# A change to a kernel

A Trainium2 kernel in Tile. Each change is traced through the code before it is run; then its result is given, and at the end why.

## The inputs

From the reference program:

~~~python
D_MODEL = 1024
BATCH = 1
SEQ = 1024
DEPTH = 1
DEC_BATCH = 8
DEC_SEQ = 1
PAST_LEN = 8192
PAGE_SIZE = 128
GLA_HEADS = 4
GLA_DK = D_MODEL // 2 // GLA_HEADS
GLA_DV = D_MODEL // GLA_HEADS
GLA_KEY_WIDTH = GLA_HEADS * GLA_DK
GLA_VAL_WIDTH = GLA_HEADS * GLA_DV
GATE_RANK = 16
GATE_TAU = 16.0
CHUNK = 64
POOL_WINDOWS = (2, 4, 8, 16)
POOL_GROUPS = 4
POOL_WIDTH = D_MODEL
POOL_GROUP_DIM = POOL_WIDTH // POOL_GROUPS
POOL_HIST = max(POOL_WINDOWS) - 1
N_MEM = 256
XA_HEADS = 4
XA_HEAD_DIM = D_MODEL // XA_HEADS
XA_WIDTH = XA_HEADS * XA_HEAD_DIM
N_BRANCH = 3
BRANCH_WIDTH = D_MODEL
EPS = 1e-6
SPLITS = (GLA_KEY_WIDTH, GLA_KEY_WIDTH, GLA_VAL_WIDTH, GLA_VAL_WIDTH, GATE_RANK,
          POOL_WIDTH, POOL_WIDTH, XA_WIDTH, XA_WIDTH, N_BRANCH * D_MODEL)
N_IN = sum(SPLITS)
kernel_name = 'gla_pool_xattn_hybrid_step'
_drawn_inputs = setup_inputs
def setup_inputs(seed: int = 0) -> dict:
    key = jax.random.key(seed)
    ks = jax.random.split(key, 24)
    f32 = jnp.float32
    nrm = lambda kk, shape, scale: jax.random.normal(kk, shape, f32) * scale
    return {
        'x_prompt': nrm(ks[0], (BATCH, SEQ, D_MODEL), 1.0),
        'x_sample': nrm(ks[1], (DEC_BATCH, DEC_SEQ, D_MODEL), 1.0),
        'mem_prompt': nrm(ks[2], (BATCH, N_MEM, D_MODEL), 1.0),
        'cache_mem_k': nrm(ks[3], (DEPTH, DEC_BATCH, N_MEM, XA_HEADS, XA_HEAD_DIM), 1.0),
        'cache_mem_v': nrm(ks[4], (DEPTH, DEC_BATCH, N_MEM, XA_HEADS, XA_HEAD_DIM), 1.0),
        'state_gla': nrm(ks[5], (DEPTH, DEC_BATCH, GLA_HEADS, GLA_DK, GLA_DV), 1.0),
        'state_pool': nrm(ks[6], (DEPTH, DEC_BATCH, POOL_HIST, POOL_WIDTH), 1.0),
        'w_in': nrm(ks[7], (DEPTH, D_MODEL, N_IN), D_MODEL ** -0.5),
        'w_a2': nrm(ks[8], (DEPTH, GATE_RANK, GLA_KEY_WIDTH), GATE_RANK ** -0.5),
        'b_a': nrm(ks[9], (DEPTH, GLA_KEY_WIDTH), 0.1),
        'gla_gain': 1.0 + nrm(ks[10], (DEPTH, GLA_VAL_WIDTH), 0.1),
        'pool_w': nrm(ks[11], (DEPTH, POOL_GROUPS, POOL_GROUP_DIM, POOL_GROUP_DIM), POOL_GROUP_DIM ** -0.5),
        'pool_scale': 1.0 + nrm(ks[12], (DEPTH, POOL_WIDTH), 0.1),
        'w_mk': nrm(ks[13], (DEPTH, D_MODEL, XA_WIDTH), D_MODEL ** -0.5),
        'w_mv': nrm(ks[14], (DEPTH, D_MODEL, XA_WIDTH), D_MODEL ** -0.5),
        'w_branch': nrm(ks[15], (DEPTH, N_BRANCH, BRANCH_WIDTH, D_MODEL), BRANCH_WIDTH ** -0.5),
        'w_out': nrm(ks[16], (DEPTH, D_MODEL, D_MODEL), D_MODEL ** -0.5),
        'norm_gain': 1.0 + nrm(ks[17], (DEPTH, D_MODEL), 0.1),
        'final_gain': 1.0 + nrm(ks[18], (D_MODEL,), 0.1),
    }
def setup_inputs(seed=0):
    import zlib
    import numpy as np
    out = dict(_drawn_inputs(seed))
    spreads = {}
    factors = {}
    for name, (base, spread) in spreads.items():
        noise = np.random.default_rng([zlib.crc32(name.encode()), seed]).standard_normal(out[name].shape)
        drawn = base * np.exp(spread * noise) if base else spread * noise
        out[name] = __import__('jax').numpy.asarray(drawn.astype(out[name].dtype))
    for name, factor in factors.items():
        out[name] = (out[name] * factor).astype(out[name].dtype)
    return out
~~~

## The kernel

This version passes the check below. Parts that the changes do not touch are left out, as marked.

~~~python
import math
from contextlib import ExitStack
import concourse.bass as bass
import concourse.tile as tile
from concourse import mybir
from concourse.masks import make_identity
from concourse._compat import with_exitstack
F32 = mybir.dt.float32
F32R = mybir.dt.float32r
I32 = mybir.dt.int32
U8 = mybir.dt.uint8
BF16 = mybir.dt.bfloat16
# ... lines 13 to 15 left out
P = 128
D = 1024
T = 1024
NS = 8
TT = T + NS
NK = D // P
NH = 4
DK = 128
DV = 256
NM = 256
EPS = 1e-6
TAU = 16.0
CH = ((0, 384), (384, 384), (768, 264))
HT = TT // 2
QT = HT // 2
CT = 256
GATE = 16
NE = 30
NR = 15
WORK_A, WORK_B = 497.6, 108.0
WINDOWS = (2, 4, 8, 16)
HIST = 15
# ... lines 38 to 44 stand in the diff
                 x_p, x_s, mem, ck, cv, st_gla, st_pool, w_in, w_a2, b_a, gla_gain,
                 pool_w, pool_scale, w_mk, w_mv, w_branch, w_out, norm_gain, final_gain,
                 y_p, y_s, o_mk, o_mv, o_gla_p, o_pool_p, o_gla_s, o_pool_s):
    nc = tc.nc
    x_p, x_s, mem = x_p[0], x_s[:, 0, :], mem[0]
    ck, cv, st_gla, st_pool = ck[0], cv[0], st_gla[0], st_pool[0]
    w_in, w_a2, b_a, gla_gain = w_in[0], w_a2[0], b_a[0], gla_gain[0]
    pool_w, pool_scale, w_mk, w_mv = pool_w[0], pool_scale[0], w_mk[0], w_mv[0]
    w_branch, w_out, norm_gain = w_branch[0], w_out[0], norm_gain[0]
    y_p, y_s = y_p[0], y_s[:, 0, :]
    o_mk, o_mv = (o[0, 0].rearrange("m h d -> m (h d)") for o in (o_mk, o_mv))
    o_gla_p, o_pool_p, o_gla_s, o_pool_s = o_gla_p[0, 0], o_pool_p[0, 0], o_gla_s[0], o_pool_s[0]
    nosync = mybir.DependencyInfo(mybir.DependencyClass.NoSync, mybir.DependencyReason.DATA)
    table = {"load": None, "others": [], "exps": [], "new": []}
    def exp_ln_table():
        load = nc.scalar.add_instruction(mybir.InstLoadActFuncSet(
            act_func_set_id=EXP_LN_SET, name=nc.get_next_instruction_name(), engine=nc.scalar.engine,
            ins=[], outs=[]))
        for i in table["others"]:
            tc.add_manual_dep(load.ins, i.ins.name, nosync, reason="table set")
        table["load"], table["others"] = load, []
    def act(out, x, func, **kw):
        i = nc.scalar.activation(out, x, func, **kw)
        if func in (AF.Sigmoid, AF.Silu):
            table["others"].append(i)
            for e in table["exps"]:
                tc.add_manual_dep(i.ins, e.ins.name, nosync, reason="table set")
        else:
            tc.add_manual_dep(i.ins, table["load"].ins.name, nosync, reason="table set")
            table["new"].append(i)
        return i
# ... lines 76 to 78 left out
    cp = ctx.enter_context(tc.tile_pool(name="cp", bufs=1))
    dr = ctx.enter_context(tc.tile_pool(name="dr", bufs=1, space=bass.MemoryType.DRAM))
    ep = ctx.enter_context(tc.tile_pool(name="ep", bufs=NE))
    wk = ctx.enter_context(tc.tile_pool(name="wk", bufs=1))
    ps = ctx.enter_context(tc.tile_pool(name="ps", bufs=1, space=bass.MemoryType.PSUM))
    ctx.enter_context(tc.manual_schedule(engines={nc.tensor.engine, nc.sync.engine}))
    def PX():
        return ps.tile([P, 512], F32, tag="px", name="px", bufs=6)
    def PZ():
        return ps.tile([P, 512], F32, tag="pz", name="pz", bufs=2)
    def shaped(t, shape):
# ... lines 90 to 93 left out
        elif len(shape) == 3:
            t = t.rearrange("p (a b c) -> p a b c", a=shape[0], b=shape[1])
        return t
    def E(shape, dt=F32, name="e"):
        return shaped(ep.tile([P, EW], dt, tag="e", name=name), shape)
    def R(shape, dt=F32, name="r"):
        return shaped(wk.tile([P, HT], dt, tag="ring", name=name, bufs=NR), shape)
    def V(shape, dt=F32, name="v"):
        return shaped(wk.tile([P, HT], dt, tag="own", name=name, bufs=4), shape)
    def WS(shape, name="ws"):
        return shaped(wk.tile([P, 512], F32, tag="ws", name=name, bufs=2), shape)
    def RAW(name):
        return wk.tile([P, 4, CT], F32, tag="raw", name=name, bufs=3)
    def W2(name, dt=F32R):
        return wk.tile([P, 4, P], dt, tag="w2", name=name, bufs=8)
    def Q(name):
        return wk.tile([P, QT], F32, tag="q", name=name, bufs=5)
    def tiny(w, name="t", bufs=7):
        return wk.tile([P, 16], F32, tag="t", name=name, bufs=bufs)[:, :w]
    ident = cp.tile([P, P], F32, name="ident")
    make_identity(nc, ident)
    smask = cp.tile([P, CT], U8, name="smask")
# ... lines 116 to 122 left out
    rows = R([P], name="rows")
    nc.vector.memset(rows, 0.0)
    def vectors():
        t = PX()
        nc.tensor.transpose(t[:, :32], rows[:32], ident[:32, :32])
        with tc.issue_after(last["r"].ins):
            nc.vector.tensor_copy(vec, t[:, :32])
    ngain, ggain, pscale, bav = vec[:, 0:8], vec[:, 8:16], vec[:, 16:24], vec[:, 24:28]
# ... lines 131 to 135 left out
    for g, w in enumerate(WINDOWS):
# ... lines 137 to 140 left out
    for g, w in enumerate(WINDOWS):
# ... lines 142 to 149 left out
    nc.vector.tensor_reduce(gm[:, 0:2], ident.rearrange("p (j e r) -> p e j r", j=4, e=2), axis=AX.XY, op=ALU.add)
    nc.vector.tensor_tensor(gm[:, 2:3], gm[:, 0:1], gm[:, 1:2], op=ALU.subtract)
    second_copy, copy_sign = gm[:, 1:2], gm[:, 2:3]
    ssq = cp.tile([P, 16], F32, name="ssq")
    nc.vector.memset(ssq, 1.0)
    smp = cp.tile([P, 32 * NS], F32, name="smp")
    brs = [cp.tile([P, NK, NS], F32, name=f"brs{n}") if n != 1 else smp[:, :NK * NS].rearrange("p (k b) -> p k b", k=NK)
           for n in range(3)]
    als = cp.tile([P, NS], F32, name="als")
    als_parts = cp.tile([P, NS], F32R, name="alsp")
    S_XQ, S_Q, S_K, S_V, S_U = 0, 8, 12, 16, 24
    def smp_of(j, n=1):
        return smp[:, NS * j:NS * (j + n)].rearrange("p (a b) -> p a b", a=n)
    def scratch(n, name, shape):
        return [dr.tile(list(shape), F32, name=f"{name}{i}") for i in range(n)]
# ... lines 165 to 171 stand in the diff
    w2_scr = scratch(NH, "w2s", (P, 2, P))
    q_scr, k_scr = (scratch(2, s, PAIR) for s in ("qsc", "ksc"))
    vt_scr = scratch(NH, "vtsc", (T, DV))
    u_scr, xq_raw = (scratch(4, s, PAIR) for s in ("usc", "xqsc"))
    mix_scr = [None if n == 0 else scratch(4, f"mixsc{n}_", (P, 2, T)) for n in range(3)]
    on_scr = scratch(NH, "onsc", (DV // 32, 32, 2, 4, 2, 64))
    m_scr = [scratch(4, f"msc{n}_", PAIR) for n in range(3)]
    br_scr = [scratch(4, f"brsc{n}_", PAIR) for n in range(3)]
    last = {}
    def split(dst_hi, dst_lo, src, scale=None):
        if scale is None:
            last["hi"] = nc.scalar.activation(dst_hi, src, AF.Copy)
            last["lo"] = nc.vector.tensor_tensor(dst_lo, src, dst_hi.bitcast(F32), op=ALU.subtract)
        else:
            nc.scalar.activation(dst_hi, src, AF.Copy, scale=scale)
            nc.vector.scalar_tensor_tensor(dst_lo, src, scale, dst_hi.bitcast(F32), op0=ALU.mult, op1=ALU.subtract)
    def split_r(src, shape, name, scale=None):
        hi, lo = R(shape, F32R, name + "h"), R(shape, F32R, name + "l")
        split(hi, lo, src, scale)
        return hi, lo
    def split_in(x, shape, name, scale=None):
        hi, lo = R(shape, F32R, name + "h"), x.bitcast(F32R)
        split(hi, lo, x, scale)
        return hi, lo
    def mm3(out, lh, ll, rh, rl, start, stop, more=False):
        nc.tensor.matmul(out, lhsT=lh, rhs=rh, start=start, stop=False, skip_group_check=more)
        nc.tensor.matmul(out, lhsT=lh, rhs=rl, start=False, stop=False, skip_group_check=more)
        nc.tensor.matmul(out, lhsT=ll, rhs=rh, start=False, stop=stop, skip_group_check=more)
    def rstd_of(ssq, inv_n, parts=P, more=None):
# ... lines 201 to 204 left out
        if more is None:
            nc.vector.tensor_scalar(v, ssq, inv_n, EPS, op0=ALU.mult, op1=ALU.add)
            act(r, v, AF.Ln)
        else:
            act(r, ssq, AF.Ln, scale=inv_n, bias=more)
            nc.vector.scalar_tensor_tensor(v, ssq, inv_n, more, op0=ALU.mult, op1=ALU.add)
        nc.vector.tensor_scalar(hv, v, -0.5, None, op0=ALU.mult)
        last["rr"] = act(r, r, AF.Exp, scale=-0.5)
        if n == 1:
            nc.vector.scalar_tensor_tensor(q, r, hv, r, op0=ALU.mult, op1=ALU.mult)
        else:
            nc.vector.tensor_tensor(q, r, r, op=ALU.mult)
            nc.vector.tensor_tensor(q, q, hv, op=ALU.mult)
        last["r"] = nc.vector.scalar_tensor_tensor(r, q, 1.5, r, op0=ALU.add, op1=ALU.mult)
        return r
    xs_t = E([D], name="xs")[:NS]
    x_t, memx = [], []
    def load_x(tb):
        x_t.append(E([D], name=f"x{tb}"))
        nc.sync.dma_start(out=x_t[tb], in_=x_p[tb * P:(tb + 1) * P, :])
    wa = R([NK, 32], name="wa")
# ... lines 226 to 228 left out
    ORDER = (2, 1, 0)
    class Pair:
        def __init__(self, src, dst, s0=None, gated=None, turned=False, branch=None):
            self.src, self.dst, self.s0, self.gated, self.raw = src, dst, s0, gated, [None, None]
            self.turned, self.branch = turned, branch
        def load(self, i, queue=nc.sync):
            raw = RAW("raw")
            queue.dma_start(out=raw, in_=self.src.rearrange("(k p) n -> p k n", p=P)[:, 4 * i:4 * i + 4])
            self.raw[i] = raw
        def operands(self):
            lo, hi = self.raw
            a11, a12, a21, a22 = lo[:, :, :P], hi[:, :, :P], lo[:, :, P:], hi[:, :, P:]
            def of(x, y, op, s=None):
                s = wk.tile([P, 4, P], F32, tag="ws", name="ws", bufs=2) if s is None else s
                nc.vector.tensor_tensor(s, x, y, op=op)
                return s
            def parts(src, name):
                h, l = W2(name + "h"), W2(name + "l")
                split(h, l, src)
                return h, l
            yield parts(a11, "a11")
            yield parts(a12, "a12")
            s1 = of(a21, a22, ALU.add)
            s2 = of(s1, a11, ALU.subtract)
            yield parts(s2, "s2")
            yield parts(s1, "s1")
            yield parts(of(a11, a21, ALU.subtract), "s3")
            yield parts(of(a12, s2, ALU.subtract, s2), "s4")
            yield parts(a22, "a22")
    def cols_of(off):
        return w_in[:, off:off + 2 * P]
    pairs = []
    for off, dst, s0, n in ((O_XQ, xq_raw, S_XQ, 4), (O_Q, q_scr, S_Q, 2), (O_K, k_scr, S_K, 2),
                            (O_V, vt_scr, S_V, 4), (O_U, u_scr, S_U, 4)):
        pairs += [Pair(cols_of(off + 2 * P * j), dst[j], s0=s0 + 2 * j, turned=off == O_V)
              for j in range(n)]
    for n in ORDER:
        pairs += [Pair(cols_of(O_M + n * D + 2 * P * j), m_scr[n][j]) for j in range(4)]
    for n, off in ((2, O_XG), (0, O_G), (1, O_PG)):
# ... lines 268 to 274 stand in the diff
    for i in range(NPAIR):
        seq += [(i, j) for j in range(1, 5)]
        if i + 1 < NPAIR:
            seq.append((i + 1, 0))
        seq += [(i, 5), (i, 6)]
    RIGHT = ("11", "21", "t2", "t1", "t3", "22", "t4")
    AHEAD = 3
    FIRST_ON_ACT = 4
    left, prep = {}, {"n": 0}
    def prepare(n):
        while prep["n"] < min(n + 1, len(seq)):
            i, j = seq[prep["n"]]
            p = pairs[i]
# ... lines 288 to 290 left out
            if (i, j) == (0, 1):
                pairs[1].load(0)
            if i + 1 < NPAIR and j in (1, 4) and i + 1 >= FIRST_ON_ACT:
                with tc.issue_after(last["hi"].ins):
                    pairs[i + 1].load(j // 4, nc.scalar)
            elif j == 4 and i + 1 < NPAIR:
                pairs[i + 1].load(1)
            elif j == 6 and i + 2 < FIRST_ON_ACT:
                pairs[i + 2].load(0)
            prep["n"] += 1
    memT, memT_done = [], []
    def mem_transposed():
        for k2 in range(NK // 2):
# ... lines 304 to 308 left out
            memT.append(R([2, NM], name="memT"))
            nc.vector.tensor_copy(memT[k2].rearrange("p j m -> p (j m)"), t)
    def mem_weights(n):
        h, o = divmod(n, 2)
        if n == 0:
            raw = [RAW("wm") for _ in range(2)]
            for i in range(2):
                nc.sync.dma_start(out=raw[i], in_=w_mk[i * 512:(i + 1) * 512, :DV].rearrange("(k p) n -> p k n", p=P))
            return [raw[i // 2][:, 2 * (i % 2):2 * (i % 2) + 2] for i in range(4)]
        raw = [R([2, DV], name="wm") for _ in range(4)]
        for i in range(4):
            nc.sync.dma_start(out=raw[i], in_=(w_mk, w_mv)[o][i * 256:(i + 1) * 256, h * DV:(h + 1) * DV]
                              .rearrange("(k p) n -> p k n", p=P))
        return raw
    def W2S(dt):
        return wk.tile([P, 2, P], dt, tag="w2s", name="w2s", bufs=1)
    gate = {}
    def gate_loads():
        for i in range(2):
            gate["w", i] = wk.tile([P, CT], F32, tag="st", name="w2r", bufs=2).rearrange("p (h n) -> p h n", h=2)
            for j in range(8):
                nc.gpsimd.dma_start(out=gate["w", i][16 * j:16 * j + GATE],
                                    in_=w_a2[:, i * CT:(i + 1) * CT].rearrange("r (h n) -> r h n", h=2))
    def gate_weights():
        for i in range(2):
            w = gate["w", i]
            hi = wk.tile([P, CT], F32R, tag="alc", name="w2h", bufs=2).rearrange("p (h n) -> p h n", h=2)
            split(hi, w.bitcast(F32R), w)
            for j, x in enumerate((hi.bitcast(F32), w)):
                for h in range(2):
                    nc.gpsimd.dma_start(out=w2_scr[2 * i + h][:, j], in_=x[:, h])
    def gate_inputs_load(i):
        for c in range(2):
            gate["al", i, c] = wk.tile([P, CT], F32, tag="st", name="alr", bufs=2)
            nc.sync.dma_start(out=gate["al", i, c], in_=al_scr[i][:, c * CT:(c + 1) * CT])
    def stacked(hi, x):
        nc.scalar.activation(hi, x, AF.Copy, scale=copy_sign)
        nc.gpsimd.tensor_scalar(x, x, second_copy, None, op0=ALU.mult)
        nc.gpsimd.tensor_tensor(hi, hi.bitcast(F32), x, op=ALU.add)
    def gate_inputs(i):
        if i == 0:
            stacked(als_parts, als)
        for c in range(2):
            hi = wk.tile([P, CT], F32R, tag="alc", name="alh", bufs=2)
            stacked(hi, gate["al", i, c])
            nc.gpsimd.dma_start(out=alp_scr[i][:, c * CT:(c + 1) * CT], in_=hi.bitcast(F32))
# ... lines 355 to 370 left out
    def mem_units():
# ... lines 372 to 375 left out
        for n in range(NH):
            h, o = divmod(n, 2)
            raw = loads.pop(0)
# ... lines 379 to 411 left out
        for n, (o, k) in enumerate(steps):
            gate_step(n)
            if k == 0:
                ts = [PZ() for _ in range(2)]
# ... lines 416 to 455 left out
    def quarter_transposed(g, h, on_act):
        for k2 in range(NK // 2):
# ... lines 458 to 465 left out
            c0 = (g % 2) * 256
            dst = h[k2][:, :, c0:c0 + 256]
            if k2 in on_act:
                for j in range(2):
                    with tc.issue_after(last["rr"].ins):
                        nc.scalar.activation(dst[:, j], t[:, j * 256:(j + 1) * 256], AF.Copy,
                                             scale=ngain[:, 2 * k2 + j:2 * k2 + j + 1])
# ... lines 473 to 495 left out
        hi, lo = (E([2, HT], F32R, name=f"o{name}{k}{j}") for j in range(2))
# ... lines 497 to 505 left out
    def operand_split(v, name):
        for x in turn.pop(("x", name)):
            wide = not isinstance(x, list)
            hi = E([2, HT], F32R, name=f"v{name}h")
            lo = x.bitcast(F32R) if wide else E([2, HT], F32R, name=f"v{name}l")
            with tc.issue_after(last["hi"].ins), tc.issue_after(last["lo"].ins):
                for y, h, l in [(x, hi, lo)] if wide else [(x[q], hi[:, q], lo[:, q]) for q in range(2)]:
                    split(h, l, y)
            ops.setdefault((v, name), []).append((hi, lo))
    def difference(x, y, out, name):
        with tc.issue_after(last["lo"].ins):
# ... lines 517 to 519 left out
    def turnover(i, j):
        for at, n in TURNS.items():
            v, step = 1 + list(TURNS).index(at), (i - at, j)
            if step == (-2, 3):
                block_loaded(n, "12", R)
                block_loaded(n, "11", R)
            elif step == (-1, 0):
                block_loaded(n, "22", R)
            elif step == (-2, 6):
                block_loaded(n, "21", V)
            elif step == (-1, 1):
                difference(turn["12"], turn["11"], turn["11"], "t1")
            elif step == (-1, 2):
                difference(turn["22"], turn["12"], turn["12"], "t3")
            elif step == (-1, 3):
                difference(turn["22"], turn["11"], turn["22"], "t2")
            elif step == (-1, 4):
                difference(turn["21"], turn["22"], turn["21"], "t4")
            elif step == (-1, 5):
                operand_loaded(n, "11")
            elif step == (0, 1):
                operand_split(v, "11")
            elif step == (0, 2):
                operand_loaded(n, "21")
            elif step == (0, 3):
                operand_split(v, "t2")
            elif step == (0, 4):
                operand_split(v, "21")
            elif step == (1, 0):
                operand_split(v, "t1")
            elif step == (0, 5):
                operand_split(v, "t3")
            elif step == (0, 6):
                operand_loaded(n, "22")
            elif step == (1, 1):
                operand_split(v, "22")
            elif step == (1, 2):
                operand_split(v, "t4")
    def version(i):
        return pairs[i].branch[0] + 1 if pairs[i].branch else 0
    def product(acc, n, start):
        i, j = seq[n]
        lh, ll = left[i, j]
        for c in range(2):
            for k in range(4):
                hi, lo = ops[version(i), RIGHT[j]][k // 2]
                rh, rl = (x[:, k % 2, c * QT:(c + 1) * QT] for x in (hi, lo))
                mm3(acc[c][:, :QT], lh[:, k, :], ll[:, k, :], rh, rl, start and k == 0, k == 3, not start)
            yield c
    def run_product(n):
        i, j = seq[n]
        p = pairs[i]
        def saved(acc, c, name):
            r = Q(name)
            nc.scalar.activation(r, acc[c][:, :QT], AF.Copy)
            return r
        def piece(t, h, c):
            return t[:, h, c * QT:(c + 1) * QT]
        def diagonal(x, e):
            if e == 0:
                return x[:, 0:16].rearrange("p (a b) -> p a b", b=4)[:, 0:4:3]
            return x[:, 4:12].rearrange("p (a b) -> p a b", b=4)
        def finish(t, e):
            rows = (slice(0, 4, 3), slice(1, 3))[e]
            if p.s0 is not None:
                nc.gpsimd.tensor_copy(diagonal(smp[:, NS * p.s0:], e), t[:, :, 512:HT])
            if p.gated:
                n, g = p.gated
                for i in range(2):
# ... lines 589 to 594 stand in the diff
                    else:
                        nc.vector.tensor_tensor(t[:, i, :512], t[:, i, :512], m, op=ALU.mult)
                ss = diagonal(brs[n].rearrange("p k b -> p (k b)")[:, 2 * NS * g:], e)
                nc.vector.tensor_tensor(t[:, :, 512:HT], t[:, :, 512:HT], ss, op=ALU.mult)
            if p.branch:
                for i, sg in enumerate(p.mix[e]):
                    nc.vector.tensor_tensor(t[:, i], t[:, i], sg, op=ALU.mult)
            if p.turned:
                for i in range(2):
                    ch, hf = divmod((0, 3, 1, 2)[2 * e + i], 2)
                    r = R([512], name="vt")
                    nc.vector.transpose(r, t[:, i, :512])
                    for q in range(4):
                        c0 = ch * P + 32 * q
# ... lines 609 to 615 stand in the diff
        def mixed(e):
            if p.gated:
                n, g = p.gated
                for i in range(2):
                    ch, hf = divmod((0, 3, 1, 2)[2 * e + i], 2)
                    src = (mix_scr[n][g][:, ch, 512 * hf:512 * hf + 512] if n else
                           on_scr[g][4 * ch:4 * ch + 4, :, hf].rearrange("b r q c x -> (b r) (q c x)"))
                    p.mix[e].append(loaded(src, [512], "mix"))
        def factors(e):
            if p.branch:
                o, n, g = p.branch
                for i in range(2):
                    row = (0, 3, 1, 2)[2 * e + i]
                    p.mix[e].append(loaded(m_scr[n][g][:, row], [HT], "sg"))
        def sigmoids(e):
            if p.branch:
                for sg in p.mix[e]:
                    with tc.issue_after(last["hi"].ins):
                        act(sg, sg, AF.Sigmoid)
        if j == 0:
            p.x = [PX() for _ in range(2)]
            p.r1, p.mix = [], ([], [])
            for c in product(p.x, n, True):
                p.r1.append(saved(p.x, c, "r1"))
                yield
        elif j == 1:
            y = [PX() for _ in range(2)]
            p.e1 = E([2, HT], name="c1")
            for c in product(y, n, True):
                nc.vector.tensor_tensor(piece(p.e1, 0, c), y[c][:, :QT], p.r1[c], op=ALU.add)
# ... lines 646 to 648 left out
        elif j == 2:
            p.r2 = []
            factors(0)
            for c in product(p.x, n, False):
                p.r2.append(saved(p.x, c, "r2"))
                yield
        elif j == 3:
            p.z = [PX() for _ in range(2)]
# ... lines 657 to 659 left out
        elif j == 4:
            sigmoids(0)
            for c in product(p.x, n, False):
                r3 = saved(p.x, c, "r3")
                nc.vector.tensor_tensor(piece(p.e1, 1, c), p.z[c][:, :QT], r3, op=ALU.add)
# ... lines 665 to 668 left out
        elif j == 5:
            p.e2 = E([2, HT], name="c2")
            mixed(1)
            factors(1)
            for c in product(p.z, n, False):
                nc.vector.tensor_tensor(piece(p.e2, 0, c), p.z[c][:, :QT], p.r2[c], op=ALU.add)
# ... lines 675 to 677 left out
        else:
            sigmoids(1)
            for c in product(p.x, n, False):
                dst = piece(p.e2, 1, c)
                if p.gated:
                    act(dst, p.x[c][:, :QT], AF.Silu)
                else:
                    nc.scalar.activation(dst, p.x[c][:, :QT], AF.Copy)
# ... lines 686 to 688 left out
    def chunk_of(scr, c):
        return scr[:, c // 2:4:2, (c % 2) * CT:(c % 2 + 1) * CT]
    def mix_chunk(n, h, c):
        return mix_scr[n][h][:, :, c * CT:(c + 1) * CT]
    def loaded(src, shape, name, alloc=None):
        t = (alloc or R)(shape, name=name)
        nc.sync.dma_start(out=t, in_=src)
        return t
# ... lines 697 to 715 left out
    def cross_scores(h, c):
# ... lines 717 to 719 left out
        for j in range(2):
            for i in range(2):
                cs = slice(j * P, (j + 1) * P)
# ... lines 723 to 741 left out
    def cross_values(h, c):
# ... lines 743 to 746 left out
        for i in range(2):
            cs = slice(i * P, (i + 1) * P)
# ... lines 749 to 772 left out
    def cross_sample(h):
        sc = wk.tile([P, 16], F32, tag="sc", name="sc", bufs=2)
        for b in range(NS):
            kcs, qb = cross["kc", h, b // 2]
            kc = kcs[b % 2]
            for a in range(2):
                nc.vector.tensor_tensor_reduce(kc[:, a, :], kc[:, a, :], qb[b % 2],
                                               scale=1.0, scalar=0.0, op0=ALU.mult, op1=ALU.add,
# ... lines 781 to 808 left out
        cs = R([2, DV], name="cs")
# ... lines 810 to 899 left out
        act(z, z, AF.Exp, scale=-1.0)
# ... lines 901 to 912 left out
    def gla_gates(h, c):
# ... lines 914 to 921 left out
        bl = b.rearrange("p (c e t) -> p c e t", e=2, t=64)[:, :, :, 63]
        dec = wk.tile([P, 4], F32, tag="dec", name="dec", bufs=3)
        d2 = dec.rearrange("p (c e) -> p c e", e=2)
        act(d2, bl, AF.Exp, scale=1.0 / TAU)
# ... lines 926 to 934 left out
        act(z, b, AF.Exp, scale=1.0 / TAU, bias=lnq_c)
# ... lines 936 to 939 left out
        act(z, b, AF.Exp, scale=-1.0 / TAU)
# ... lines 941 to 943 left out
        act(z, z, AF.Exp, scale=1.0 / TAU)
        nc.vector.tensor_tensor(k, k, z, op=ALU.mult)
        gla["g", h, c] = kq, kiqi, decp
    def gla_within(h, pr):
        c, cs = pr // 2, slice((pr % 2) * P, (pr % 2 + 1) * P)
        kq, kiqi, _ = gla["g", h, c]
# ... lines 950 to 960 left out
    def gla_recur(h, pr):
        c, cs = pr // 2, slice((pr % 2) * P, (pr % 2 + 1) * P)
        hi, lo = gla["w", h, pr]
        vh, vl = (x[:, pr % 2] for x in gla["vs", h, c])
        _, kiqi, decp = gla["g", h, c]
        st = gla.get(("st", h))
# ... lines 967 to 972 left out
        s2 = wk.tile([P, DV], F32, tag="st", name="st", bufs=2)
# ... lines 974 to 983 left out
        on, sq = gla["o", h, c]
# ... lines 985 to 994 left out
    def gla_out(h, c):
        on, _ = gla["o", h, c]
# ... lines 997 to 1008 left out
    def gla_sample(h):
# ... lines 1010 to 1018 left out
        act(dec, m, AF.Exp, scale=1.0 / TAU)
        nc.vector.tensor_scalar(qm[:, :, 0], smp_of(S_Q + h)[:, 0], DK ** -0.5, None, op0=ALU.mult)
        yield 2
        ks = smp_of(S_K + h)[:, 0]
        def fetch(b0):
            s0 = loaded(st_gla[b0:b0 + 2, h].rearrange("b k v -> k b v"), [2, DV], "s0", V)
            vb = V([2, DV], name="vb")
            nc.sync.dma_start(out=vb, in_=v_scr[h][b0:b0 + 2].partition_broadcast(P))
            return s0, vb
# ... lines 1028 to 1107 left out
    def pool_steps():
        def group_fetch(g):
            raw = loaded(pool_w[g].rearrange("(k p) n -> p k n", p=P), [2, DV], "pwr", V)
# ... lines 1111 to 1114 left out
        for g, w in enumerate(WINDOWS):
            raw, hist = fetched
# ... lines 1117 to 1134 left out
            def rows(c):
                c0 = (c % 2) * CT
                for i in range(2):
                    u = R([HALO + CT], name="u")
                    row = 2 * i + c // 2
# ... lines 1140 to 1168 left out
            def mixed(c):
# ... lines 1170 to 1172 left out
                for i in range(2):
                    cs = slice(i * P, (i + 1) * P)
# ... lines 1175 to 1231 left out
    def emit(n, ahead=AHEAD):
        prepare(n + ahead)
        if seq[n] == (27, 0):
            streams[0].rest()
            other_table()
        elif seq[n] == (36, 0):
            streams[1].rest()
        for _ in run_product(n):
            fill()
    for a in range(2):
        memx.append(E([D], name=f"memx{a}"))
# ... lines 1243 to 1245 left out
    for n, src in ((0, norm_gain), (8, gla_gain), (16, pool_scale), (24, b_a)):
        nc.gpsimd.dma_start(out=rows[n:n + src.shape[0] // P], in_=src.rearrange("(k p) -> k p", p=P))
    small_loads()
    for tb in range(4):
        load_x(tb)
    next(memory)
    pairs[0].load(0)
    for tb in range(4, 8):
        load_x(tb)
    pairs[0].load(1)
# ... lines 1256 to 1268 left out
    ts = PZ()
    for k in range(NK):
        nc.tensor.transpose(ts[:, k * NS:(k + 1) * NS], xs_t[:, k * P:(k + 1) * P], ident[:NS, :NS])
    tss = brs[0].rearrange("p k b -> p (k b)")
    nc.vector.tensor_copy(tss, ts[:, :64])
    sample_columns(tss, 0, hA)
    operand("11", 0, hA[0])
    with tc.issue_after(last["hi"].ins), tc.issue_after(last["lo"].ins):
        prepare(0)
    with tc.issue_after(last["hi"].ins), tc.issue_after(last["lo"].ins):
        operand("11", 1, hA[1])
    next(memory)
    emit(0, 0)
    for k in range(2):
        operand("21", k, hA[k + 2])
    with tc.issue_after(last["hi"].ins), tc.issue_after(last["lo"].ins):
# ... lines 1285 to 1291 left out
    with tc.issue_after(last["al"].ins):
        nc.gpsimd.dma_start(out=o_pool_s[:, 0:HIST - 1, :], in_=st_pool[:, 1:HIST, :])
    emit(1, 0)
# ... lines 1295 to 1299 left out
    for k in range(2):
        nc.vector.tensor_tensor(hA[k], hB[k], hA[k], op=ALU.subtract)
        t2.append(E([2, HT], name="t2"))
# ... lines 1303 to 1305 left out
    next(memory)
    for k in range(2):
        operand("t1", k, hA[k])
    emit(2, 1)
    next(memory)
    for k in range(2):
        nc.vector.tensor_tensor(hB[k], hB[k + 2], hB[k], op=ALU.subtract)
        operand("t3", k, hB[k])
    emit(3, 1)
    next(memory)
    for k in range(2):
        operand("22", k, hB[k + 2])
    emit(4)
# ... lines 1319 to 1417 stand in the diff
        for k in range(4 * g, 4 * g + 4, 2):
            w = E([2, 512], name="wos")
# ... lines 1420 to 1427 stand in the diff
    ORDERS = ((0, 1, 8, 2, 3, 4, 9, 5, 6, 7), (0, 1, 8, 2, 3, 9, 4, 5, 6, 7))
    rows_, sums = {}, {}
    def row_block(t, tb, hf, a, b, ks):
        c0 = (tb // 4) * HT + (tb % 4) * P
        for k in ks:
# ... lines 1433 to 1441 stand in the diff
            m = P if tb < 8 else NS
            if tb >= 8:
# ... lines 1444 to 1450 stand in the diff
                if tb == 8:
                    continue
                tb = 8
            if hf == 0:
                x = (E([D], name="y") if tb < 8 else RAW("ys").rearrange("p a b -> p (a b)"))[:m]
                nc.sync.dma_start(out=x, in_=x_p[tb * P:(tb + 1) * P] if tb < 8 else x_s)
                rows_[tb], sums[tb] = x, smp[:m, 64 + 4 * tb:68 + 4 * tb]
            x, sq = rows_[tb], sums[tb]
            end = hf and tb == 7
            ends = [256, 512] if end else [512]
            if end:
                yl = RAW("yl").rearrange("p a b -> p (a b)")
                nc.vector.tensor_tensor(yl[:, :512], x[:, :512], fg[:, :512], op=ALU.mult)
            n, a = hf, 0
# ... lines 1465 to 1471 stand in the diff
                nc.scalar.activation(t[:m, :b - a], x[:, cs], AF.Square, accum_out=sq[:, n:n + 1])
                if end:
                    nc.vector.tensor_tensor(yl[:, cs], x[:, cs], fg[:, cs], op=ALU.mult)
                    if a == 0:
                        so_far = tiny(1, "sf")
                        nc.vector.tensor_tensor(so_far, sq[:, 0:1], sq[:, 1:2], op=ALU.add)
                        nc.vector.tensor_scalar(so_far, so_far, 1.0 / D, EPS, op0=ALU.mult, op1=ALU.add)
                n, a = n + 1, b
            if hf == 0:
                continue
            dst = y_p[tb * P:(tb + 1) * P] if tb < 8 else y_s
            if end:
                r = rstd_of(sq[:, 2:3], 1.0 / D, more=so_far)
                nc.vector.tensor_scalar(yl[:, :640], yl[:, :640], r, None, op0=ALU.mult)
                nc.sync.dma_start(out=dst[:, :640], in_=yl[:, :640])
                nc.scalar.activation(yl[:, 640:], yl[:, 640:], AF.Copy, scale=r)
                nc.scalar.dma_start(out=dst[:, 640:], in_=yl[:, 640:])
                continue
            nc.vector.tensor_tensor(sq[:, 0:1], sq[:, 0:1], sq[:, 1:2], op=ALU.add)
            r = rstd_of(sq[:, 0:1], 1.0 / D, m)
            for h2 in range(2):
                hs = slice(h2 * 512, (h2 + 1) * 512)
                nc.vector.scalar_tensor_tensor(x[:, hs], x[:, hs], r, fg[:m, hs], op0=ALU.mult, op1=ALU.mult)
                nc.sync.dma_start(out=dst[:, hs], in_=x[:, hs])
_INS = ['x_prompt', 'x_sample', 'mem_prompt', 'cache_mem_k', 'cache_mem_v', 'state_gla', 'state_pool',
        'w_in', 'w_a2', 'b_a', 'gla_gain', 'pool_w', 'pool_scale', 'w_mk', 'w_mv', 'w_branch', 'w_out',
# ... lines 1498 to 1502 left out
def kernel(**inputs):
# ... lines 1504 to 1510 left out
    for name in _INS:
        a = _np.ascontiguousarray(inputs[name])
        arrays[f"in_{name}_dram"] = a
        args.append(nc.dram_tensor(f"in_{name}_dram", a.shape, _mybir.dt.from_np(a.dtype), kind="ExternalInput").ap())
    for i, (shape, dtype) in enumerate(_OUTS):
        dt = _mybir.dt.from_np(_np.dtype(dtype))
        args.append(nc.dram_tensor(f"out_{i}_dram", shape, dt, kind="ExternalOutput").ap())
# ... lines 1518 to 1520 left out
    return tuple(r.results[0][f"out_{i}_dram"] for i in range(len(_OUTS)))
~~~

## The check

Each version is built for the chip and then run in the instruction-level simulator with its race detector on. The run must end, and the outputs must be finite and agree with the reference within bounds. A version can fail by a data race, a semaphore race, a deadlock, NaN or inf, wrong values, a read of memory that it has not written, or a refusal by the build. The simulator fills memory that was never written with NaN and refuses most reads of bytes that still belong to an earlier tile. Tile gives a tile its slot at its first write; tiles of one tag take their slots in the order in which the code first writes them, while other ready work may be reordered; a deadlock over slots is found when the kernel is built.

## Change 1, to the kernel above

~~~diff
--- before.py
+++ after.py
@@ -38,7 +38,7 @@
 O_Q, O_K, O_V, O_G, O_A, O_U, O_PG, O_XQ, O_XG, O_M = (
     0, 512, 1024, 2048, 3072, 3088, 4112, 5136, 6160, 7184)
 EW = 1032
-NBR = 2
+NBR = 3
 EXP_LN_SET = 6
 @with_exitstack
 def trunk_kernel(ctx: ExitStack, tc: tile.TileContext,
@@ -165,7 +165,7 @@
     PAIR = (P, 4, HT)
     xq_scr, v_scr = scratch(NH, "xqs", (NS, 256)), scratch(NH, "vs", (NS, 256))
     pt_scr = scratch(4 * NH, "pts", (8, 32, 4, 64))
-    acc_scr = [scratch(4, f"acc{n}_", PAIR) for n in range(2)]
+    acc_scr = scratch(4, "acc", PAIR)
     mkv_scr = [scratch(NH, f"mkvs{o}", (P, 2, DV)) for o in range(2)]
     al_scr = scratch(2, "als", (P, HT))
     alp_scr = scratch(2, "alps", (P, 512))
@@ -268,7 +268,7 @@
         pairs += [Pair(cols_of(off + 2 * P * j), br_scr[n][j], gated=(n, j)) for j in range(4)]
     pairs.append(pairs.pop(27))
     for o, n in enumerate(ORDER[:NBR]):
-        pairs += [Pair(w_branch[n][:, 2 * P * j:2 * P * (j + 1)], acc_scr[o][j], branch=(o, n, j)) for j in range(4)]
+        pairs += [Pair(w_branch[n][:, 2 * P * j:2 * P * (j + 1)], acc_scr[j], branch=(o, n, j)) for j in range(4)]
     NPAIR = len(pairs)
     TURNS = {39 + 4 * o: ORDER[o] for o in range(NBR)}
     seq = [(0, 0)]
@@ -589,6 +589,8 @@
                     ch, hf = divmod((0, 3, 1, 2)[2 * e + i], 2)
                     m = p.mix[e][i]
                     if n == 0:
+                        with tc.issue_after(last["hi"].ins):
+                            nc.scalar.activation(m, m, AF.Copy, scale=ggain[:, 2 * g + ch:2 * g + ch + 1])
                         x = m.rearrange("p (q w k) -> p w q k", q=4, w=4)
                         y = t[:, i, :512].rearrange("p (w q k) -> p w q k", q=4, w=4)
                         nc.vector.tensor_tensor(y, y, x, op=ALU.mult)
@@ -609,7 +611,10 @@
                         nc.gpsimd.dma_start(out=p.dst[512 * hf:512 * hf + 512, c0:c0 + 32].rearrange("(t r) c -> r t c", r=32),
                                             in_=r[32 * q:32 * q + 32].rearrange("r (t c) -> r t c", c=32))
                 return
-            nc.gpsimd.dma_start(out=p.dst[:, rows, :], in_=t)
+            if p.branch and p.branch[0]:
+                nc.gpsimd.dma_start(out=p.dst[:, rows, :], in_=t, accum_op=ALU.add)
+            else:
+                nc.gpsimd.dma_start(out=p.dst[:, rows, :], in_=t)
         def gate(t, h):
             if p.gated:
                 act(t[:, h], t[:, h], AF.Silu)
@@ -1319,99 +1324,56 @@
     for k in range(2):
         nc.vector.tensor_tensor(hA[k + 2], hA[k + 2], t2[k], op=ALU.subtract)
         operand("t4", k, hA[k + 2])
-    def branch_k(n, k):
-        hi, lo = E([2, HT], F32R, name=f"bh{n}"), E([2, HT], F32R, name=f"bl{n}")
-        for hf in range(2):
-            row = br_scr[n][k // 2][:, 2 * (k % 2) + hf]
-            raw = loaded(row[:, :512], [512], "brr")
-            split(hi[:, hf, :512], lo[:, hf, :512], raw, None if n else ggain[:, k:k + 1])
-        nc.sync.dma_start(out=brs[n][:, k].rearrange("p (h b) -> p h b", h=2),
-                          in_=br_scr[n][k // 2][:, 2 * (k % 2):2 * (k % 2) + 2, 512:HT])
-        split(hi[:, :, 512:HT], lo[:, :, 512:HT], brs[n][:, k].rearrange("p (h b) -> p h b", h=2))
-        return hi.rearrange("p h t -> p (h t)"), lo.rearrange("p h t -> p (h t)")
-    units = [(o, ORDER[o], d) for o in range(NBR, 3) for d in range(NK)]
-    inputs = {}
-    def fetch(u):
-        o, n, d = units[u]
-        raw = RAW("wbr").rearrange("p a b -> p (a b)").rearrange("p (k n) -> p k n", k=NK)
-        nc.sync.dma_start(out=raw, in_=w_branch[n][:, d * P:(d + 1) * P].rearrange("(k p) n -> p k n", p=P))
-        w = []
-        for i in range(2):
-            h, l = W2("wbh"), W2("wbl")
-            split(h, l, raw[:, 4 * i:4 * i + 4])
-            w.append((h, l))
-        sig = E([TT], name="sig")
-        nc.sync.dma_start(out=sig.rearrange("p (h t) -> p h t", h=2), in_=m_scr[n][d // 2][:, 2 * (d % 2):2 * (d % 2) + 2])
-        acc = E([TT], name="acc")
-        nc.sync.dma_start(out=acc.rearrange("p (h t) -> p h t", h=2),
-                          in_=acc_scr[o - 1][d // 2][:, 2 * (d % 2):2 * (d % 2) + 2])
-        more = [loaded(acc_scr[0][d // 2][:, 2 * (d % 2) + q], [HT], "acm") for q in range(2)] if NBR == 2 else []
-        inputs[u] = w, sig, acc, more
-    br = []
-    for n in range(5, len(seq)):
-        for _ in range({7: 2, 5: 1, 4: 1, 3: 1, 2: 1, 1: 1}.get(len(seq) - n, 0)):
-            br.append(branch_k(ORDER[NBR], len(br)))
-        if n == len(seq) - 2:
-            fetch(0)
-        emit(n)
-        turnover(*seq[n])
-    br.append(branch_k(ORDER[NBR], 7))
-    mg, late = [None] * NK, []
-    mgs = R([NK, 32], name="mgs")
-    for k in range(0, NK, 4):
-        nc.gpsimd.memset(mgs[:, k:k + 4], 0.0)
-    def mg_split(d, s):
-        hi, lo = E([TT], F32R, name=f"mg{d}h"), E([TT], F32R, name=f"mg{d}l")
-        split(hi, lo, s)
-        mg[d] = hi, lo
-        nc.gpsimd.tensor_copy(mgs[:, d, :NS].rearrange("p (h b) -> p h b", h=2),
-                              s.rearrange("p (h t) -> p h t", h=2)[:, :, 512:HT])
-    wo = {}
-    def w_out_unit(k, hf):
-        raw = loaded(w_out[k * P:(k + 1) * P, 512 * hf:512 * hf + 512], [512], "wor", WS)
+    mg, mgx, wo = {}, {}, {}
+    def merged_loaded(d):
+        mgx[d] = E([2, HT], name=f"mg{d}l")
+        nc.sync.dma_start(out=mgx[d], in_=acc_scr[d // 2][:, 2 * (d % 2):2 * (d % 2) + 2])
+    def merged_split(d):
+        x, hi = mgx[d], E([2, HT], F32R, name=f"mg{d}h")
+        with tc.issue_after(last["hi"].ins), tc.issue_after(last["lo"].ins):
+            nc.vector.tensor_copy(mg["s"][:, d, :NS].rearrange("p (h b) -> p h b", h=2), x[:, :, 512:HT])
+            split(hi, x.bitcast(F32R), x)
+        mg[d] = tuple(y.rearrange("p h t -> p (h t)") for y in (hi, x.bitcast(F32R)))
+    def w_out_loaded(k, hf):
+        wo[k, hf] = loaded(w_out[k * P:(k + 1) * P, 512 * hf:512 * hf + 512], [512], "wor", WS if hf else None)
+    def w_out_split(k, hf):
         if hf and k < 4:
             hi, lo = (W2("wo").rearrange("p a b -> p (a b)") for _ in range(2))
         elif hf:
             e = E([2, 512], F32R, name="woe")
             hi, lo = e[:, 0], e[:, 1]
-        elif k < 2:
-            hi, lo = V([512], F32R, "woh"), V([512], F32R, "wol")
         else:
-            hi, lo = R([512], F32R, "woh"), R([512], F32R, "wol")
-        split(hi, lo, raw)
+            hi, lo = ((V if k < 2 else R)([512], F32R, "wo") for _ in range(2))
+        with tc.issue_after(last["hi"].ins), tc.issue_after(last["lo"].ins):
+            split(hi, lo, wo[k, hf])
         wo[k, hf] = hi, lo
-    for u, (o, n, d) in enumerate(units):
-        if d == 0 and o > NBR:
-            br = [branch_k(n, k) for k in range(NK)]
-        if u + 1 < len(units):
-            fetch(u + 1)
-        w, sig, acc, more = inputs.pop(u)
-        act(sig, sig, AF.Sigmoid)
-        for q, x in enumerate(more):
-            nc.vector.tensor_tensor(acc[:, q * HT:(q + 1) * HT], acc[:, q * HT:(q + 1) * HT], x, op=ALU.add)
-        ts = [PX() for _ in CH]
-        for k in range(NK):
-            lh, ll = (x[:, k % 4, :] for x in w[k // 4])
-            for t, (c0, cw) in zip(ts, CH):
-                mm3(t[:, :cw], lh, ll, br[k][0][:, c0:c0 + cw], br[k][1][:, c0:c0 + cw], k == 0, k == NK - 1)
-        for t, (c0, cw) in zip(ts, CH):
-            cs = slice(c0, c0 + cw)
-            nc.vector.tensor_tensor(sig[:, cs], t[:, :cw], sig[:, cs], op=ALU.mult)
-            nc.vector.tensor_tensor(sig[:, cs], acc[:, cs], sig[:, cs], op=ALU.add)
-        if o < 2:
-            nc.gpsimd.dma_start(out=acc_scr[o][d // 2][:, 2 * (d % 2):2 * (d % 2) + 2],
-                                in_=sig.rearrange("p (h t) -> p h t", h=2))
-        else:
-            if d < 5:
-                mg_split(d, sig)
-            else:
-                late.append((d, sig))
-            if d >= 2:
-                w_out_unit(d - 2, 0)
-    w_out_unit(6, 0)
-    w_out_unit(7, 0)
-    for d, s in late:
-        mg_split(d, s)
+    def zeros():
+        t = wk.tile([P, CT], F32, tag="st", name="mgs", bufs=2).rearrange("p (k b) -> p k b", k=NK)
+        nc.vector.memset(t, 0.0)
+        return t
+    def closing(i, j):
+        at = seq.index((i, j)) - seq.index((49, 0))
+        if at == 0:
+            mg["s"] = zeros()
+        if 1 <= at < 9:
+            w_out_split(at - 1, 0)
+        if 0 <= at < 8:
+            w_out_loaded(at, 0)
+        if (i, j) == (50, 6):
+            merged_loaded(0)
+            merged_loaded(1)
+        elif i == 51 and j in (2, 3):
+            merged_loaded(2 * j - 2)
+            merged_loaded(2 * j - 1)
+        if i == 51 and j in (2, 3, 4):
+            merged_split(2 * j - 4)
+            merged_split(2 * j - 3)
+    for n in range(5, len(seq)):
+        emit(n)
+        turnover(*seq[n])
+        closing(*seq[n])
+    for d in range(6, NK):
+        merged_loaded(d)
     own = []
     def own_weights(i):
         hf, g = divmod(i, 2)
@@ -1420,8 +1382,15 @@
             nc.sync.dma_start(out=w, in_=w_out[k * P:(k + 2) * P, 512 * hf:512 * hf + 512].rearrange("(k p) n -> p k n", p=P))
             own.extend([w[:, 0], w[:, 1]])
     own_weights(0)
+    for k in range(2):
+        w_out_loaded(k, 1)
     for k in range(NK):
-        w_out_unit(k, 1)
+        if k == 4:
+            for d in range(6, NK):
+                merged_split(d)
+        w_out_split(k, 1)
+        if k < 6:
+            w_out_loaded(k + 2, 1)
     exp_ln_table()
     fg = RAW("fg").rearrange("p a b -> p (a b)")
     nc.sync.dma_start(out=fg, in_=final_gain.partition_broadcast(P))
@@ -1433,9 +1402,9 @@
             wh, wl = (w[:, a:b] for w in wo[k, hf])
             th, tl = (y[:, c0:c0 + P] for y in mg[k])
             mm3(t[:, :b - a], th, tl, wh, wl, k == 0, k == NK - 1)
-    begun = [PX() for _ in range(2)]
-    for ks in (range(5), range(5, NK)):
-        for tb in range(2):
+    begun = [PX() for _ in range(6)]
+    for ks in (range(6), range(6, NK)):
+        for tb in range(6):
             row_block(begun[tb], tb, 0, 0, 512, ks)
     for hf, order in enumerate(ORDERS):
         for tb in order:
@@ -1444,7 +1413,7 @@
                 if tb == 8:
                     ts = PX()
                 for j in range(4):
-                    nc.tensor.matmul(ts[32 * j:32 * j + 32], lhsT=mgs[:, 4 * (tb - 8) + j], rhs=own.pop(0),
+                    nc.tensor.matmul(ts[32 * j:32 * j + 32], lhsT=mg["s"][:, 4 * (tb - 8) + j], rhs=own.pop(0),
                                      start=tb == 8, stop=tb == 9)
                 if 2 * hf + tb < 11:
                     own_weights(2 * hf + tb - 7)
@@ -1465,7 +1434,7 @@
             for b in ends:
                 t = ts if tb == 8 else begun.pop(0) if begun else PX()
                 cs = slice(512 * hf + a, 512 * hf + b)
-                if tb < 8 and (hf or tb > 1):
+                if tb < 8 and (hf or tb > 5):
                     row_block(t, tb, hf, a, b, range(NK))
                 for j in range(4 if tb == 8 else 1):
                     nc.vector.tensor_tensor(x[:, cs], t[32 * j:32 * j + m, :b - a], x[:, cs], op=ALU.add)
~~~

### Trace

1. The diff, in order.
- `NBR = 3`: `pairs`, `TURNS` and `seq` grow.
- `acc_scr = scratch(4, "acc", PAIR)`: one DRAM set instead of two; the `Pair` destination becomes `acc_scr[j]`.
- `finish`: for n == 0 an in-place ACT Copy of `m` with a `ggain` scale.
- `finish`: the store becomes an accumulating gpsimd DMA for `p.branch[0]` nonzero.
- `branch_k`, `fetch` and the unit loop go; `merged_loaded`, `merged_split`, `w_out_loaded`, `w_out_split`, `zeros` and `closing` come (tags e, ring, own, st, ws, w2).
- The second half of w_out is loaded two ahead in "ws".
- `begun` has 6 "px" tiles; k splits at 6; `tb > 5`.
- `mg["s"]` replaces `mgs`.

2. Pair indices. The projection pairs are 4+2+2+4+4 = 16, then 12 for m, then 12 gated: 40. `pairs.append(pairs.pop(27))` moves `m_scr[0][3]` to index 39. Branch pairs are 40..43 (n=2), 44..47 (n=1), 48..51 (n=0). `TURNS` is {39:2, 43:1, 47:0}, and `version(i)` gives 1, 2, 3. For at=47, v=3: "11" is split at (47,1), before (48,0), which follows (47,4). `operand_loaded(0,"11")` at (46,5) comes after (47,0), the last use of the old "11". The last turnover step is (48,2), "t4", used at (48,6). Every operand exists before its product, and `m_scr[0][3]`, written by pair 39, is first read by pair 51.

3. Is the gain applied once, on the right channel? The removed code scaled `br_scr[0][k // 2]` row `2*(k%2)+hf`, columns :512, by `ggain[:, k]`, and left 512:HT unscaled. Now row = (0,3,1,2)[2e+i] gives `ch, hf`, and the scale column is `2 * g + ch`, with g = k//2 and ch = k%2: the same column. The partition of `t` is the channel, and the rearrangement of `m` moves only free elements. Sample columns use `ss` and stay unscaled, as before. The Copy is traced before the multiply that reads `m`, so Tile orders them. A [128,1] scale pointer is a legal ACT operand.

4. The accumulating store. For acc_scr[0]: pair 40 has `branch[0]` = 0 and stores plainly rows (0,3) then (1,2); all four rows are defined. Pair 44 adds, pair 48 adds. The Trainium skill's DMA page warns that an accumulate reads its destination and writes later, so it needs the completion semaphore of the earlier DMA. These are traced accesses to one DRAM tile, and Tile emits that wait. Within one DMA every element is named once. The page allows accumulation only from GpSimd, and this is `nc.gpsimd`; both dtypes are F32, so nothing casts.

5. Are the merged loads after all three adds? `merged_loaded(0)` and (1) run at (50,6) and read acc_scr[0], last added at (48,6). d=2,3 at (51,2) read acc_scr[1], finished at (49,6). d=4,5 at (51,3) read acc_scr[2], finished at (50,6). d=6,7 run after the loop, past (51,6). Row slice `2*(d%2)` to +2 covers pieces of both stores; each store is traced earlier, so the load waits.

6. Ring slots (15). Sequence from at=0: (49,0), (48,5), (48,6), (49,1), (49,2), (49,3), (49,4), (50,0), (49,5). Splits k=at-1: k=0,1 take four "own" tiles of 4, whose turnover blocks were read by (48,2). k=2..7 take two ring tiles each. At (49,5) the code holds k=2..6: 10, raw 7: 1, `factors(1)`: 2; then split of 7 adds 2, total 15. That equals NR. The earlier `factors(0)` tiles were consumed when c1 completed at (49,4), since both its pieces are written by then. Afterwards 12 stay held and each factors call needs 2: 14. No request waits on a later instruction. The unprinted lines of those branches are not visible, so nothing further is claimed from them.

7. E slots (30). Version 3 holds 7·4 = 28 at most, plus c1 and c2. At (50,6), "11" is dead: 24 + c2 + 2 loaded = 27. At (51,2): 16 operands + c1 + 4 x + 2 hi = 23. At (51,3): 12 + 1 + 6 x + 4 hi = 23. At (51,4): 8 + 1 + 12 = 21. In the tail: mg 16, own 2, woe 4, y 8 = 30, the same as in the earlier tail, and own tiles are popped before the next `own_weights`. It fits.

8. Other tags. "ws": two loads, then split k before load k+2, so at most two live. "w2": k<4 takes 8 of 8, after the left operands of (51,6) are finished. "st": `zeros` needs one of two after the streams have ended; 8·32 = 256 elements match CT. "raw": fg, ys, yl, three of three.

9. `merged_split` data. `tensor_copy` reads x[:, :, 512:HT] (2×4 values into `:NS` = 8) before `split` overwrites x with lo; Tile keeps that write after the read. `memset` covers the remaining 24 columns, so `mg["s"][:, 4*(tb-8)+j]`, indices 0..7, is [P,32] wholly written. hi and lo are written through F32R views, and both halves are flattened to 1032 columns.

10. PSUM. Six `begun` tiles use the six px banks after pair 51 has drained. First trip: tb 0..5 accumulate k=0..5, needing mg[0..5] and wo[k,0]; second trip k=6,7, start only at k==0, stop at 7. Each group has its own bank, so no `first_mm` clears another. Then order 0, 1, 8: `ts` is a seventh tile, first written after tb 0 and 1 gave up their banks; 4 + 1 live. Pops follow 0,1,2,3,4,5, with 9 using `ts` in between; 6 and 7 take fresh tiles, and `tb > 5` recomputes exactly those. Does a deadlock hide in `ts`? No: the evacuation of tb 0 needs its own matmuls and its loaded `x`, not `ts`.

11. Removed readers. `brs[n]` reloads vanish with `branch_k`; its remaining printed use is `ss` in `finish`, written elsewhere. `mgs` and `inputs` have no leftover reference in the printed lines. `issue_after` edges point to earlier-traced instructions, so by themselves they close no cycle. Sigmoids for pairs 48..51 precede `exp_ln_table()`.

12. Weighing: no certain fault was found. The riskiest new access is the accumulating DMA into `acc_scr[j]`, closed by the plain store for `branch[0]` = 0 and Tile's ordering on that DRAM tile. The next risk is the ring at exactly 15 at (49,5). The forecast is a pass, with some doubt left for deadlock over slots.

Verdict before the run: it passes the check (chance of passing: 77 in 100).

### Result

The version passed the check. It also gave the right result on a Trainium2 chip.

## Why change 1 passed

A near version deadlocked:

~~~text
DeadlockException: Deadlock detected!
Tile y_18693 (needed by I-18694, InstDMACopy from kernel.py::1423) is waiting for a slot of tag 'e' of pool 'ep' (bufs=30); all of that tag's slots are held by mg0h_18281, mg0l_18201, mg1h_18285, mg1l_18203, mg2h_18323, mg2l_18277, mg3h_18327, mg3l_18279, mg4h_18366, mg4l_18319, mg5h_18370, mg5l_18321, mg6h_18476, mg6l_18436, mg7h_18480, mg7l_18438, woe_18456, woe_18457, woe_18459, woe_18460, woe_18462, woe_18463, woe_18465, woe_18466, y_18645, y_18649, y_18662, y_18666, y_18670, y_18689.
If the tiles on a line above must be live at the same time, raise bufs= for their tag or give some of them another tag.
[cut]
~~~

From that version to this one (the hunks that bear on the fault; 2 others are left out):

~~~diff
--- before.py
+++ after.py
@@ -1332,31 +1332,32 @@
         x, hi = mgx[d], E([2, HT], F32R, name=f"mg{d}h")
         with tc.issue_after(last["hi"].ins), tc.issue_after(last["lo"].ins):
-            nc.vector.tensor_copy(mgs[:, d, :NS].rearrange("p (h b) -> p h b", h=2), x[:, :, 512:HT])
+            nc.vector.tensor_copy(mg["s"][:, d, :NS].rearrange("p (h b) -> p h b", h=2), x[:, :, 512:HT])
             split(hi, x.bitcast(F32R), x)
         mg[d] = tuple(y.rearrange("p h t -> p (h t)") for y in (hi, x.bitcast(F32R)))
     def w_out_loaded(k, hf):
+        wo[k, hf] = loaded(w_out[k * P:(k + 1) * P, 512 * hf:512 * hf + 512], [512], "wor", WS if hf else None)
+    def w_out_split(k, hf):
         if hf and k < 4:
-            hi, x = W2("woh").rearrange("p a b -> p (a b)"), W2("wol", F32).rearrange("p a b -> p (a b)")
+            hi, lo = (W2("wo").rearrange("p a b -> p (a b)") for _ in range(2))
         elif hf:
-            hi, x = (ep.tile([P, 512], dt, tag="e", name="woe") for dt in (F32R, F32))
+            e = E([2, 512], F32R, name="woe")
+            hi, lo = e[:, 0], e[:, 1]
         else:
-            tag, bufs = ("own", 4) if k < 2 else ("ring", NR)
-            hi, x = (wk.tile([P, 512], dt, tag=tag, name="wo", bufs=bufs) for dt in (F32R, F32))
-        nc.sync.dma_start(out=x, in_=w_out[k * P:(k + 1) * P, 512 * hf:512 * hf + 512])
-        wo[k, hf] = hi, x
-    def w_out_split(k, hf):
-        hi, x = wo[k, hf]
+            hi, lo = ((V if k < 2 else R)([512], F32R, "wo") for _ in range(2))
         with tc.issue_after(last["hi"].ins), tc.issue_after(last["lo"].ins):
-            split(hi, x.bitcast(F32R), x)
-        wo[k, hf] = hi, x.bitcast(F32R)
-    mgs = R([NK, 32], name="mgs")
-    for k in range(0, NK, 4):
-        nc.gpsimd.memset(mgs[:, k:k + 4], 0.0)
+            split(hi, lo, wo[k, hf])
+        wo[k, hf] = hi, lo
+    def zeros():
+        t = wk.tile([P, CT], F32, tag="st", name="mgs", bufs=2).rearrange("p (k b) -> p k b", k=NK)
+        nc.vector.memset(t, 0.0)
+        return t
     def closing(i, j):
         at = seq.index((i, j)) - seq.index((49, 0))
+        if at == 0:
+            mg["s"] = zeros()
+        if 1 <= at < 9:
+            w_out_split(at - 1, 0)
         if 0 <= at < 8:
             w_out_loaded(at, 0)
-        if 2 <= at < 10:
-            w_out_split(at - 2, 0)
         if (i, j) == (50, 6):
             merged_loaded(0)
~~~

The tightest place is tag "e" of pool "ep", `bufs=30`, in the closing rows. The `y` tiles for tb 0 to 7 are allocated at `hf == 0` and kept in `rows_` until `hf == 1`, so eight stay live together. Beside them stay sixteen `mg` tiles, a hi and a low half for each of eight d.

The passing version keeps the second-half w_out operands for k = 4..7 in four tiles: `e = E([2, 512], F32R, name="woe")`, then `hi, lo = e[:, 0], e[:, 1]`. With two "wos" tiles the total is 16 + 4 + 8 + 2 = 30.

The near version took two "e" tiles for each such k: `hi, x = (ep.tile([P, 512], dt, tag="e", name="woe") for dt in (F32R, F32))`. Its message lists 16 mg, 8 woe and 6 y, all 30 slots, while the next y waits. By the order 0, 1, 8, 2, 3, 4, 9, 5, 6 that is likely tb 6. The y and woe tiles are needed in the second half, whose sync loads and stores come after the waiting load in the order that `manual_schedule` fixes for `nc.sync`, so nothing frees a slot. No "wos" tile is in the list; 16 + 8 + 8 exceeds 30 without them. The rule, that live tiles of a tag may not exceed its bufs, comes from the code and the message. The build stopped, so nothing reached a chip.

The trace in hindsight. The forecast was right. Step 7 decided it: "mg 16, own 2, woe 4, y 8 = 30" recounts exactly, and it is the count that the near version exceeds. Step 11 is false in a detail: it says of `brs[n]` that "its remaining printed use is `ss` in `finish`", but `tss = brs[0].rearrange("p k b -> p (k b)")` is printed too, written by a `tensor_copy` and read by `sample_columns`. That use precedes the main loop and harms nothing. Steps 6 and 7 lean on left-out lines for what `block_loaded` and `operand_loaded` allocate. The pass settles the doubt over slots, the ring at 15 included, and the chip run gave the right result as well.

To carry over. When operands move between tags or are packed differently, sum the tiles of each tag that live across the last loop, counting tiles and not bytes, and compare with `bufs`. Here two 512-wide halves in one "e" tile fit where two tiles did not.
